# A change to a kernel

A Trainium2 kernel in raw Bass. Each change is traced through the code before it is run; then its result is given, and at the end why.

## The inputs

From the reference program:

~~~python
D_MODEL = 1024
BATCH = 1
SEQ = 512
DEPTH = 1
DEC_BATCH = 1
DEC_SEQ = 512
PAST_LEN = 128
RET_HEADS = 4
RET_DK = 128
RET_DV = 256
RET_CHUNK = 128
ATT_GROUPS = ((128, 1), (512, 4), (2048, 16))
ATT_HEADS_PER_GROUP = 8
ATT_HEADS = ATT_HEADS_PER_GROUP * len(ATT_GROUPS)
ATT_DH = 64
N_EXPERTS = 16
EC_CAPACITY_FACTOR = 2
EXPERT_HIDDEN = 2048
ROPE_THETA = 10000.0
EPS = 1e-6
N_BRANCHES = 2
RQ = RET_HEADS * RET_DK
RV = RET_HEADS * RET_DV
AQ = ATT_HEADS * ATT_DH
A_OUT = ATT_HEADS_PER_GROUP * ATT_DH
IN_COLS = 2 * RQ + 2 * RV + 3 * AQ + N_BRANCHES * D_MODEL
kernel_name = "hybrid_retention_dilated_attn_ec_moe_encoder"
_drawn_inputs = setup_inputs
def setup_inputs(seed: int = 0) -> dict:
    key = jax.random.key(seed)
    ks = jax.random.split(key, 20)
    f32 = jnp.float32
    def nrm(k, shape, scale):
        return jax.random.normal(k, shape, f32) * scale
    base_decay = jnp.log(1.0 - 2.0 ** (-5.0 - jnp.arange(RET_HEADS, dtype=f32)))
    return {
        "x_prompt": nrm(ks[0], (BATCH, SEQ, D_MODEL), 1.0),
        "x_sample": nrm(ks[1], (DEC_BATCH, DEC_SEQ, D_MODEL), 1.0),
        "norm_mix": 1.0 + nrm(ks[2], (DEPTH, D_MODEL), 0.02),
        "w_in": nrm(ks[3], (DEPTH, D_MODEL, IN_COLS), D_MODEL ** -0.5),
        "ret_log_decay_fwd": base_decay[None] * jnp.exp(nrm(ks[4], (DEPTH, RET_HEADS), 0.1)),
        "ret_log_decay_bwd": base_decay[None] * jnp.exp(nrm(ks[5], (DEPTH, RET_HEADS), 0.1)),
        "ret_norm": 1.0 + nrm(ks[6], (DEPTH, RV), 0.02),
        "w_ret_out": nrm(ks[7], (DEPTH, RV, D_MODEL), RV ** -0.5),
        "w_att_out": nrm(ks[8], (DEPTH, A_OUT, D_MODEL), A_OUT ** -0.5),
        "w_out": nrm(ks[9], (DEPTH, D_MODEL, D_MODEL), D_MODEL ** -0.5),
        "norm_ffn": 1.0 + nrm(ks[10], (DEPTH, D_MODEL), 0.02),
        "w_router": nrm(ks[11], (DEPTH, D_MODEL, N_EXPERTS), D_MODEL ** -0.5),
        "w_exp_gate": nrm(ks[12], (DEPTH, N_EXPERTS, D_MODEL, EXPERT_HIDDEN), D_MODEL ** -0.5),
        "w_exp_up": nrm(ks[13], (DEPTH, N_EXPERTS, D_MODEL, EXPERT_HIDDEN), D_MODEL ** -0.5),
        "w_exp_down": nrm(ks[14], (DEPTH, N_EXPERTS, EXPERT_HIDDEN, D_MODEL), EXPERT_HIDDEN ** -0.5),
        "norm_final": 1.0 + nrm(ks[15], (D_MODEL,), 0.02),
    }
def setup_inputs(seed=0):
    import zlib
    import numpy as np
    out = dict(_drawn_inputs(seed))
    spreads = {}
    factors = {'norm_mix': 3.18, 'ret_norm': 4.974, 'norm_ffn': 3.349, 'norm_final': 2.857}
    for name, (base, spread) in spreads.items():
        noise = np.random.default_rng([zlib.crc32(name.encode()), seed]).standard_normal(out[name].shape)
        drawn = base * np.exp(spread * noise) if base else spread * noise
        out[name] = __import__('jax').numpy.asarray(drawn.astype(out[name].dtype))
    for name, factor in factors.items():
        out[name] = (out[name] * factor).astype(out[name].dtype)
    return out
~~~

## The kernel

This version passes the check below. Parts that the changes do not touch are left out, as marked.

~~~python
from contextlib import ExitStack, contextmanager
import numpy as np
import concourse.bass as bass
from concourse import mybir
F32 = mybir.dt.float32
F32R = mybir.dt.float32r
BF16 = mybir.dt.bfloat16
F16 = mybir.dt.float16
U32 = mybir.dt.uint32
ALU = mybir.AluOpType
ACT = mybir.ActivationFunctionType
AXX = mybir.AxisListType.X
P = 128
D = 1024
KC = D // P
T = 512
NB = 2
NT = T // P
RH, RDK, RDV = 4, 128, 256
# ... lines 20 to 22 left out
CAP = 2 * T // NE
# ... lines 24 to 27 left out
NA, NBC, NC = 256, 384, 256
COLS = NC // P
UNIT = KC * NBC
HEADS_LOOP = RH - 1
PIECES = ((0, 3), (3, 6), (6, 8))
PER_HEAD = {"w": 6, "piece": 18, "proj": 24, "tr": 30, "sc": 20, "out": 6, "turn": 16, "rope": 16, "ret": 1,
            "score": 8, "step": 8, "link": 11}
PER_COL = {"w": 4, "piece": 4, "proj": 4 * COLS, "mix": COLS, "hi": COLS}
PER_BATCH = {"proj": 136, "mix": 8, "lo": 12}
HEAD_TILES = 96
# ... lines 38 to 44 stand in the diff
RAW_SLOTS, SPLIT_SLOTS = 8, 4
EARLY_SPLITS = 3
UNITS = NE * 24
START = 1
class Tally:
    def __init__(self, slots=1):
        self.slots, self.items, self.laps, self.k = slots, 0, 0, 0
    def n(self, more=0):
        return self.items + (self.k + more)
# ... lines 54 to 57 left out
    def lap(self):
# ... lines 59 to 75 left out
def head_schedule():
    order = "P S0 P D0 P P T0 S1 P U0 D1 P P T1 S2 P U1 D2 P P T2 S3 P U2 D3 P"
    tiles = [(u, i) for u in range(3) for i in range(NT)]
# ... lines 79 to 91 left out
    assert not tiles and not behind
    return out
def attention_schedule(tail):
    extra = {0: (("T", 3),), 1: (("U", 3),), 2: (("V",), ("G",)), 3: (("K", 0), ("K", 1)),
# ... lines 96 to 108 left out
def opening_schedule(follows):
    words = attention_schedule(False)
    if follows:
        with_tile = {0: (("H", 0), ("L", 1), ("N", 2), ("M", 3), ("H", 1)), 1: (("L", 2), ("N", 3), ("H", 2)),
# ... lines 113 to 120 stand in the diff
            out.extend(with_tile.get(n, ()))
            n += 1
# ... lines 123 to 129 stand in the diff
        out.extend(ahead[i:i + 1])
    out += [("D", 1, 0), *ahead[NT:NT + 1], ("M", 0), ("D", 1, 1), *ahead[NT + 1:], ("N", 0), ("M", 1), ("D", 1, 2), ("L", 0), ("N", 1), ("M", 2),
            ("D", 1, 3)]
    if last:
# ... lines 134 to 137 left out
FIRST_COLUMN = {(0, 0): (("T", 3),), (0, 1): (("U", 3), ("V",), ("G",)), (1, 0): (("K", 0), ("K", 1)),
# ... lines 139 to 148 left out
def hybrid_encoder(nc, x, w_a, w_b, w_c, w_ca, w_d, w_router, gain_c, gain_rows, decays, norm_final,
# ... lines 150 to 152 left out
    with ctx:
        base = 16512
        cursor = [base]
        def put(name, shape, dt, at=None):
# ... lines 157 to 162 left out
        ident, _, _ = put("ident", [P, P], F32)
        tables_at = cursor[0]
        rope_r, _, _ = put("rope_r", [P, NT, 2, RDK // 2], F32)
        rope_a, _, _ = put("rope_a", [P, RES, 2, DH // 2], F32)
        mask0, _, _ = put("mask0", [P, 7 * P], BF16)
        mask12, _, _ = put("mask12", [P, 2 * P], BF16)
        dist, _, _ = put("dist", [P, 2, 7 * P], F16)
        tables_end = cursor[0]
        gain, _, _ = put("gain", [P, KC], F32)
        decay_all, _, _ = put("decay_all", [P, RH, 2], F32)
        router, _, _ = put("router", [P, KC, NE], F32)
        small, small_at, _ = put("small", [P, 64], F32)
# ... lines 175 to 177 left out
        rstd = small[:, 8:12]
# ... lines 179 to 186 left out
        x_rstd = small[:, 60:64]
# ... lines 188 to 194 left out
        eps = small[:, 42:43]
        row_ms = small[:, 60:61]
        row_inv = small[:, 61:62]
        h_hi, h_at, _ = put("h_hi", [P, KC, T], F32R)
        h_lo, _, _ = put("h_lo", [P, KC, T], F32R)
        ret_t, ret_at, _ = put("ret_t", [P, KC, T], F32)
        att_t, att_at, _ = put("att_t", [P, HP, T], F32)
        xr, _, _ = put("xr", [P, NT, D], F32, at=h_at)
        gain_row, _, _ = put("gain_row", [P, D], F32, at=att_at)
        gain_ffn, _, _ = put("gain_ffn", [P, D], F32, at=att_at + 4 * D)
        w_at = cursor[0]
        w_raw = [put(f"w_raw{i}", [P, UNIT], F32)[0] for i in range(2)]
        w_hi = [put(f"w_hi{i}", [P, UNIT], F32R)[0] for i in range(2)]
        w_lo = [put(f"w_lo{i}", [P, UNIT], F32R)[0] for i in range(2)]
# ... lines 209 to 216 left out
        norm2_t, _, _ = put("norm2_t", [P, KC, P], F32, at=att_at)
        xt, _, _ = put("xt", [P, NT, D], F32, at=ret_at)
        r_lo, _, _ = put("r_lo", [P, KC, T], F32R, at=ret_at)
# ... lines 220 to 223 left out
        prob_t, prob_at, _ = put("prob_t", [P, 2, RES + 2, T], F32)
        rqk_t, _, _ = put("rqk_t", [P, 2, T], F32)
        v_r, _, _ = put("v_r", [P, NT, RDV], F32)
        swish, _, _ = put("swish", [P, NT, RDV], F32)
        rot1 = [put(f"rot1_{i}", [P, 256], F32)[0] for i in range(2)]
        rot2 = [put(f"rot2_{i}", [P, 256], F32)[0] for i in range(2)]
        v_next, _, _ = put("v_next", [P, NT - 1, P], F32)
        assert cursor[0] <= 229344, cursor[0]
        sd, _, sd_size = put("sd", [P, NT, T], F32, at=prob_at + 8192)
        decay, _, _ = put("decay", [P, 7 * P], F32, at=prob_at + 8192 + sd_size)
        cursor[0] = area
        gates, _, _ = put("gates", [P, 2, COLS, T], F32)
        a_hi, _, _ = put("a_hi", [P, HP, T], F32R)
        a_lo, _, _ = put("a_lo", [P, HP, T], F32R, at=att_at)
        r_hi, _, _ = put("r_hi", [P, KC, T], F32R)
        assert cursor[0] == prob_at + 8192
        mixed_hi, _, _ = put("mixed_hi", [P, KC, T], F32R)
        mixed_lo, _, _ = put("mixed_lo", [P, KC, T], F32R)
        assert cursor[0] <= 229344
        cursor[0] = area
        norm2, _, _ = put("norm2", [P, NT, D], F32)
        xr2, _, _ = put("xr2", [P, NT, D], F32)
        best, _, _ = put("best", [48, CAP], F32)
        best_at, _, _ = put("best_at", [48, CAP], U32)
        best_f, _, _ = put("best_f", [48, CAP], F32)
        assert cursor[0] <= area + 36864
        aff, _, _ = put("aff", [P, NT, NE], F32, at=prob_at + 8192 + 2 * 4 * KC * T)
        cursor[0] = w_at
        m_raw = [put(f"m_raw{i}", [P, MK, MN], F32)[0] for i in range(2)]
        m_gate, _, _ = put("m_gate", [P, NE], F32)
        m_index, _, _ = put("m_index", [P, NE], U32)
        gate_now, _, _ = put("gate_now", [P, 8], F32)
        index_get, _, _ = put("index_get", [P, 8], U32)
        index_add, _, _ = put("index_add", [P, 8], U32)
# ... lines 258 to 261 left out
        final_gain, _, _ = put("final_gain", [P, D], F32)
# ... lines 263 to 268 left out
        hid_hi, _, _ = put("hid_hi", [P, KC, P], F32R)
        hid_lo, _, _ = put("hid_lo", [P, KC, P], F32R)
# ... lines 271 to 280 left out
        xs, _, _ = put("xs", [P, D], F32)
        xs_hi, _, _ = put("xs_hi", [P, KC, P], F32R)
        xs_lo, _, _ = put("xs_lo", [P, KC, P], F32R)
        m_swish, _, _ = put("m_swish", [P, MN], F32)
        hid, _, _ = put("hid", [P, MN], F32)
        scaled, _, _ = put("scaled", [P, D], F32)
# ... lines 287 to 295 left out
        def sem(name):
            return ctx.enter_context(nc.semaphore(name))
# ... lines 298 to 302 left out
        s_wraw = [sem(f"weights_loaded{i}") for i in range(2)]
        s_whi = sem("weights_hi")
        s_wlo = [sem(f"weights_lo{i}") for i in range(2)]
# ... lines 306 to 308 left out
        s_tr_free = [sem(f"transposed_read{i}") for i in range(2)]
# ... lines 310 to 312 left out
        s_out_free = [sem(f"outputs_read{i}") for i in range(2)]
        s_gated = sem("outputs_gated")
        s_link = sem("vector_step_done")
# ... lines 316 to 321 stand in the diff
        s_bias = sem("half_mean_square_scaled")
        s_std = sem("deviation_ready")
        s_xn = sem("tile_normalised")
# ... lines 325 to 335 left out
        s_exp = sem("probabilities")
        s_prob = sem("probabilities_scaled")
        s_merged = sem("merged")
# ... lines 339 to 345 stand in the diff
        s_aff = sem("affinities")
        s_store_x = [sem(f"mixed_tokens_stored{i}") for i in range(NT)]
        s_store_n = [sem(f"normalised_tokens_stored{i}") for i in range(NT)]
# ... lines 349 to 351 left out
        s_mraw = [sem(f"expert_weights_loaded{i}") for i in range(RAW_SLOTS)]
# ... lines 353 to 362 left out
        s_gather = sem("tokens_gathered")
# ... lines 364 to 392 left out
        def all_read(eng, frees, t, but=0):
            done = Tally(2)
            done.items, done.laps, done.k = t.items, t.laps, t.k - but
            eng.wait_ge(frees[0], START + done.lap + done.slot)
            eng.wait_ge(frees[1], START + done.lap)
        def natural(i):
            return slice(i * P, (i + 1) * P)
        def head_rows(a):
            return slice(DH * a, DH * (a + 1))
# ... lines 402 to 404 left out
        def tile_read(eng, proj):
            eng.wait_ge(s_proj_free[proj.slot], START + proj.lap + 1)
# ... lines 407 to 415 left out
        def _(sp):
            sp.dma_start(ident[:, :], ident_c).then_inc(s_ident, 16)
            t = {"w": Tally(2)}
            w = t["w"]
            def load_unit(src, size):
                sp.wait_ge(s_wlo[w.slot], START + w.lap)
                sp.dma_start(w_raw[w.slot][:, 0:size], src).then_inc(s_wraw[w.slot], 16)
                w.k += 1
            def load_retention(h):
                for u in range(3):
                    load_unit(w_a[h, u], KC * NA)
# ... lines 427 to 441 stand in the diff
                load_retention(RH - 1)
                with rolled(sp, D // NC, t, {"w": 4}) as n:
                    load_unit(w_c[n, 0], KC * NC)
                    load_unit(w_c[n, 1], KC * NC)
                    load_unit(w_ca[n], HP * NC)
                    load_unit(w_c[n, 2], KC * NC)
                load_unit(w_d[0], KC * NC)
                load_unit(w_d[1], KC * NC)
                sp.wait_ge(s_proj, done + GATES_DONE)
                apart(sp, s_apart_sp)
                for i in range(NT):
                    sp.dma_start(xr[:, i, :], x_res[b, i]).then_inc(s_xr[i], 16)
                sp.wait_ge(s_proj, done + ATT_OUT_DONE)
                apart(sp, s_apart_sp)
                sp.dma_start(gain_ffn[:, :], gain_rows[1]).then_inc(s_gain2, 16)
                if b < NB - 1:
                    sp.dma_start(gain_row[:, :], gain_rows[0]).then_inc(s_gain, 16)
                load_unit(w_d[2], KC * NC)
                load_unit(w_d[3], KC * NC)
# ... lines 461 to 473 stand in the diff
                    .then_inc(s_mraw[raw.slot], 16)
                raw.k += 1
                unit.k += 1
# ... lines 477 to 483 left out
            def load_expert(e, last):
# ... lines 485 to 487 left out
                if not last:
# ... lines 489 to 493 left out
            with rolled(sp, NE - 1, mt, {"raw": 24, "unit": 24}) as e:
                load_expert(e, False)
            load_expert(NE - 1, True)
            sp.wait_ge(s_added, 16 * (NE - 1))
            for i in range(NB * NT):
                sp.dma_start(y_tile[i][:, :], y[P * i:P * (i + 1), :]).then_inc(s_y[i], 16)
            for i in range(NB * NT):
                sp.wait_ge(s_yout, i + 1)
                sp.dma_start(out[i // NT, i % NT], y_tile[i][:, :]).then_inc(s_stored[i % 2], 16)
            sp.wait_ge(s_rows_stored, 16)
        @block.gpsimd
        def _(pool):
            for each in primed:
                pool.sem_inc(each, START)
# ... lines 508 to 514 left out
            turn, mix, proj, w, piece = t["turn"], t["mix"], t["proj"], t["w"], t["piece"]
# ... lines 516 to 520 left out
            def split_piece(size, part):
                lo, hi = PIECES[part]
                cols = slice(size // 8 * lo, size // 8 * hi)
                piece.k += 1
                pool.wait_ge(s_whi, piece.n())
                apart(pool, s_apart_pool)
                ins = pool.tensor_tensor(w_lo[w.slot][:, cols], w_raw[w.slot][:, cols],
                                         w_hi[w.slot][:, cols].bitcast(F32), ALU.subtract)
                if hi == 8:
                    ins.then_inc(s_wlo[w.slot], 1)
                    w.k += 1
            def run(schedule, sizes=None):
                sizes = list(sizes) if sizes else None
                for what, *arg in schedule:
                    if what == "P":
                        if sizes is None or arg[0] == 0:
                            add_rotation()
                        proj.k += 1
                    if what == "W" and sizes is None:
                        piece.k += 1
                        if arg[0] == len(PIECES) - 1:
                            w.k += 1
                    elif what == "W":
# ... lines 544 to 559 stand in the diff
            def seam_step(what, arg, b):
                if what == "D":
                    half, i = arg
                    if half == 0 and i < 2:
                        w.k += 1
                        piece.k += 1
                    if half == 1:
                        tile_read(pool, proj)
                        apart(pool, s_apart_pool)
# ... lines 569 to 578 stand in the diff
                for what, *arg in opening_schedule(b > 0):
                    if what == "P":
                        run([(what, *arg)])
                    elif what == "W":
# ... lines 583 to 585 left out
                with rolled(pool, HEADS_LOOP, t, PER_HEAD):
                    run(head_schedule(), (KC * NA, KC * NA, KC * NBC))
# ... lines 588 to 590 left out
                piece.k += PER_COL["piece"] * (D // NC) + 1
# ... lines 592 to 602 left out
            for i in range(EARLY_SPLITS):
                pool.wait_ge(s_mhi, i + 1)
                pool.tensor_tensor(m_lo[i][:, :, :], m_raw[i][:, :, :], m_hi[i][:, :, :].bitcast(F32),
                                   ALU.subtract).then_inc(s_mlo, 1)
            all_stored(pool, NB)
            def gather(e, nth):
# ... lines 609 to 617 left out
                ).then_inc(s_gather, 16)
            def add(e, nth):
                pool.tensor_copy(index_add[:, 0:1], m_index[:, bass.ds(e, 1)]).then_inc(s_igot, 1)
                pool.wait_ge(s_igot, nth)
                pool.wait_ge(s_scaled, START + e + 1)
# ... lines 623 to 632 left out
            pool.wait_ge(s_gather, 16)
            gather(1, 1)
            with pool.Fori(0, NE - 2) as e:
                pool.wait_ge(s_mtr, e * 6 + 6)
                pool.wait_ge(s_gather, e * 16 + 32)
# ... lines 638 to 647 left out
            ).then_inc(s_gather, 16)
# ... lines 649 to 659 left out
        def _(pe):
            t = some("w", "proj", "tr", "sc", "out", "rope", "ret", "step")
            w, proj, tr, sc, outs = t["w"], t["proj"], t["tr"], t["sc"], t["out"]
            def project(cols, chunks, hi, lo, tokens, opening=None):
                sl = w.slot
                wh = w_hi[sl][:, 0:chunks * cols].rearrange("p (c n) -> p c n", c=chunks)
# ... lines 666 to 675 stand in the diff
                last.then_inc(s_proj, 1)
                proj.k += 1
            def project_out(half, i, mixed):
                pe.wait_ge(s_proj_free[proj.slot], START + proj.lap)
                blocks = [a[:, :].rearrange("p (k n) -> p k n", n=NC) for a in (d_hi, d_lo, last_hi, last_lo)]
                for c in range(KC):
# ... lines 682 to 688 left out
                    for n, (a, v) in enumerate(((mixed_hi, wh), (mixed_hi, wl), (mixed_lo, wh))):
                        for u, each in enumerate(v):
                            last = pe.matmul(ps_proj[:, proj.slot, 0:2 * NC] if half == 0 else
# ... lines 692 to 694 left out
                last.then_inc(s_proj, 1)
                proj.k += 1
            def project_turned(chunks, hi, lo, cc, ready=None):
                sl = w.slot
                wh = w_hi[sl][:, 0:chunks * NC].rearrange("p (c n) -> p c n", c=chunks)
                wl = w_lo[sl][:, 0:chunks * NC].rearrange("p (c n) -> p c n", c=chunks)
                pe.wait_ge(s_proj_free[proj.slot], START + proj.lap)
                for c in range(chunks):
                    if ready is not None and c in ready:
                        pe.wait_ge(s_lo, ready[c])
                    for n, (v, a) in enumerate(((wh, hi), (wl, hi), (wh, lo))):
                        last = pe.matmul(ps_proj[:, proj.slot, :], v[:, c, natural(cc)], a[:, c, :],
                                         start=c == n == 0, stop=c == chunks - 1 and n == 2)
                last.then_inc(s_proj, 1)
                proj.k += 1
            def unit_ready():
                pe.wait_ge(s_wlo[w.slot], START + w.lap + 1)
            def transposes(ins, rows=P, cols=P):
                pe.wait_ge(s_tr_free[tr.slot], START + tr.lap)
                if rows < P:
                    apart(pe, s_apart_pe)
                for j, a in enumerate(ins):
                    last = pe.transpose(ps_tr[0:cols, tr.slot, rows * j:rows * (j + 1)], a,
                                        ident[0:rows, 0:rows])
                last.then_inc(s_tr, 1)
                tr.k += 1
            def attention_step(what, arg):
# ... lines 722 to 736 left out
                elif what == "D":
# ... lines 738 to 741 left out
                    for g in (1, 2):
                        for a in range(2):
                            last = pe.matmul(ps_sc[:, a, P * (g - 1):P * g], qk_t[g][head_rows(a), 0, natural(r)],
                                             qk_t[g][head_rows(a), 1, natural(r)], start=True, stop=True)
                            if g == 2:
                                last.then_inc(s_sc, 1)
# ... lines 748 to 755 left out
                elif what == "V":
# ... lines 757 to 762 left out
                    for g in (1, 2):
                        for r in range(RES):
                            for a in range(2):
                                last = pe.matmul(ps_out[head_rows(a), a, natural(r)], v_a[g][:, r, head_rows(a)],
                                                 prob_t[:, a, RES + g - 1, natural(r)],
                                                 start=False, stop=g == 2 and r == RES - 1)
                                if g == 2 and r == RES - 1:
                                    last.then_inc(s_out, 1)
                                    outs.k += 1
            def retention_step(what, arg):
                ret = t["ret"]
                if what == "K":
# ... lines 775 to 777 left out
                    pe.wait_ge(s_sc_free[sc.slot], START + sc.lap)
# ... lines 779 to 781 left out
                elif what == "O":
# ... lines 783 to 786 left out
                    pe.wait_ge(s_out_free[outs.slot], START + outs.lap)
                    for j in range(NT):
                        last = pe.matmul(ps_out[:, outs.slot, 0:RDV], sd[:, j, natural(i)], v_r[:, j, :],
                                         start=j == 0, stop=j == NT - 1)
                    last.then_inc(s_out, 1)
# ... lines 792 to 798 left out
            turned, operand = {}, {}
            def seam_step(what, arg, b):
                i = arg[-1]
                if what == "D":
                    half = arg[0]
                    if i == 0:
                        for _ in range(2):
                            unit_ready()
                            w.k += 1
                    project_out(half, i, b * PER_BATCH["mix"])
                elif what == "H":
                    pe.wait_ge(s_xn, (b + 1) * NT + i + 1)
                    for half in range(2):
# ... lines 812 to 827 stand in the diff
                elif what == "B":
                    pe.wait_ge(s_aff, b * NT + i + 1)
                    transposes([aff[:, i, :]], cols=NE)
            def run(schedule, kind, b=None):
                for what, *arg in schedule:
                    if what == "P":
                        u, i = arg
                        opening = None
                        if kind == "open" and u == 0:
                            all_read(pe, s_tr_free, tr, but=tr.k - turned[i])
                            if i == 0:
                                opening = b
                        elif i == 0:
                            unit_ready()
                        project(NA if kind == "head" else NBC, KC, h_hi, h_lo, natural(i), opening)
# ... lines 843 to 884 left out
            for a in (best_f, best):
                pe.wait_ge(s_best, 1)
                pe.wait_ge(s_tr_free[tr.slot], START + tr.lap)
# ... lines 888 to 891 left out
            unit, slot, mtr, step = mt.values()
            def use(ps, hi, lo, chunk, first, last):
                pe.wait_ge(s_mlo, unit.n(1))
# ... lines 895 to 916 left out
            def expert_transposes(ins):
                for half in range(2):
                    if mtr.k >= 2:
                        pe.wait_ge(s_tlo, mtr.n(-1))
                    for j in range(4):
                        last = pe.transpose(ps_t[:, half, natural(j)], ins[:, natural(4 * half + j)],
                                            ident[:, :])
                    last.then_inc(s_mtr, 1)
# ... lines 925 to 928 left out
            def token_transposes(nth):
                pe.wait_ge(s_gather, nth)
# ... lines 931 to 963 left out
        def _(act):
# ... lines 965 to 967 left out
            def split_unit(size, part=None):
                lo, hi = (0, 8) if part is None else PIECES[part]
                cols = slice(size // 8 * lo, size // 8 * hi)
# ... lines 971 to 976 left out
            def split_out(n):
                act.wait_ge(s_wraw[w.slot], w.lap * 16 + 16)
                act.wait_ge(s_proj, START + began[0])
                act.activation(out_hi[n], shaped(w_raw[w.slot], n), ACT.Copy).then_inc(s_whi, 1)
# ... lines 981 to 984 left out
            def projected(dst, src):
                act.wait_ge(s_proj, START + proj.n(1))
# ... lines 987 to 993 left out
            def attention_step(what, arg, tail, opening=0):
                score = t["score"]
                if what == "R":
# ... lines 997 to 1001 left out
                    act.activation(dst[:, :, P * i:P * (i + 1)],
                                   ps_tr[:, tr.slot, 0:2 * P].rearrange("p (a n) -> p a n", a=2),
                                   ACT.Copy).then_inc(s_tr_free[tr.slot], 1)
# ... lines 1005 to 1007 left out
                elif what == "D":
                    sc.k += 2
                    for a in range(2):
                        act.wait_ge(s_sm, START + score.n(1))
# ... lines 1012 to 1014 left out
                elif what == "T":
                    r = arg[0]
                    if r == 0:
                        act.wait_ge(s_out, START + outs.n())
                    for a in range(2):
                        act.wait_ge(s_tr, tr.n(1))
                        act.activation(prob_t[:, a, 0:RES, natural(r)],
                                       ps_tr[:, tr.slot, :].rearrange("p (a n) -> p a n", a=RES),
                                       ACT.Copy).then_inc(s_tr_free[tr.slot], 1)
# ... lines 1024 to 1026 left out
                elif what == "V":
                    outs.k += 2
                    if tail:
                        all_read(act, s_proj_free, proj)
                        act.wait_ge(s_out, START + outs.n())
                        act.activation(v_a[0][:, 0:NT - 1, :], v_next[:, :, :], ACT.Copy)
            def retention_step(what, arg):
# ... lines 1034 to 1041 left out
                elif what == "O":
# ... lines 1043 to 1047 left out
                    if i == NT - 1:
                        act.wait_ge(s_rvar, ret.n(1))
                        act.activation(ret_rstd, ret_inv, ACT.Sqrt).then_inc(s_rrstd, 1)
# ... lines 1051 to 1055 left out
            def seam_step(what, arg, b):
                i = arg[-1]
                if what == "X":
# ... lines 1059 to 1062 left out
                    act.wait_ge(s_eps, 1)
                    act.wait_ge(s_xms, (b + 1) * NT + i + 1)
                    act.activation(x_ms[:, i:i + 1], x_ms[:, i:i + 1], ACT.Sqrt, bias=eps, scale=1.0 / D)\
                        .then_inc(s_xstd, 1)
                elif what == "D":
# ... lines 1068 to 1073 left out
                    cols = slice(T * half, T * (half + 1))
                    sums = half_ms if half == 0 else ms
                    act.activation(norm2[:, NORM2_PLACE[i], cols], xr2[:, i, cols], ACT.Square,
                                   accum_out=sums[:, i:i + 1]).then_inc(s_ms, 1)
                    proj.k += 1
                    if half == 1:
                        act.wait_ge(s_bias, b * NT + i + 1)
                        act.wait_ge(s_ms, (2 * b + 1) * NT + i + 1)
                        act.activation(ms[:, i:i + 1], ms[:, i:i + 1], ACT.Sqrt, bias=half_bias[:, i:i + 1],
# ... lines 1083 to 1093 stand in the diff
                        all_read(act, s_proj_free, proj)
                    for half in range(2):
                        act.wait_ge(s_tr, tr.n(1))
                        operand_hi(h_hi[:, 4 * half:4 * half + 4, natural(i)],
                                   ps_tr[:, tr.slot, :].rearrange("p (c n) -> p c n", c=4))
                        tr.k += 1
                elif what == "N":
# ... lines 1101 to 1103 left out
                    act.activation(norm2_t[:, 0:4, :], ps_tr[:, tr.slot, :].rearrange("p (c n) -> p c n", c=4),
                                   ACT.Copy).then_inc(s_tr_free[tr.slot], 1)
# ... lines 1106 to 1112 left out
            def run(schedule, kind, sizes, tail=False, b=None):
                sizes = list(sizes)
                for what, *arg in schedule:
# ... lines 1116 to 1121 left out
                    elif what == "P":
# ... lines 1123 to 1125 left out
                        if kind != "head":
                            t["turn"].k += 1
                            if (u, i) == (0, 0) and not tail:
                                act.wait_ge(s_out, START + outs.n())
# ... lines 1130 to 1139 left out
                            projected((v_r if u == 1 else swish)[:, i, :], ps_proj[:, proj.slot, 0:NA])
                        proj.k += 1
                    elif what in "RSDTUV":
                        attention_step(what, arg, tail, b if kind == "open" else 0)
# ... lines 1144 to 1149 stand in the diff
                run(opening_schedule(b > 0), "open", (bb, bb, a), b=b)
                if b == 0:
                    act.wait_ge(s_tables, 16 * n_tables)
                with rolled(act, HEADS_LOOP, t, PER_HEAD):
# ... lines 1154 to 1156 left out
                def mixed_his(first):
                    for cc in range(COLS):
                        act.wait_ge(s_merged, START + t["mix"].n(1))
# ... lines 1160 to 1200 left out
                def next_column(n, last=None):
                    for what, u, cc in column_schedule(False):
# ... lines 1203 to 1206 left out
                        if u < 2:
                            act.wait_ge(s_proj, START + proj.n(1))
# ... lines 1209 to 1222 left out
            raw, slot, unit, done, mtr, step = mt.values()
            def split_units(n=4):
                for _ in range(n):
                    act.wait_ge(s_mraw[raw.slot], raw.lap * 16 + 16)
                    if unit.k >= SPLIT_SLOTS:
                        act.wait_ge(s_used, unit.n(1 - SPLIT_SLOTS))
# ... lines 1229 to 1326 left out
        def _(dve):
# ... lines 1328 to 1334 left out
            def split_unit(size, part=None):
                lo, hi = (0, 8) if part is None else PIECES[part]
                cols = slice(size // 8 * lo, size // 8 * hi)
                dve.wait_ge(s_whi, t["piece"].n(1))
                ins = dve.tensor_tensor(w_lo[w.slot][:, cols], w_raw[w.slot][:, cols],
# ... lines 1340 to 1376 left out
            def attention_step(what, arg, att_head):
# ... lines 1378 to 1380 left out
                elif what == "S":
                    dve.wait_ge(s_tr, tr.n())
                    dve.wait_ge(s_sm, START + score.n())
# ... lines 1384 to 1393 left out
                elif what == "D":
                    dve.wait_ge(s_tr, tr.n())
                    for a in range(2):
# ... lines 1397 to 1405 left out
                        dve.tensor_scalar(shift[:, a:a + 1], top[:, 2 * a:2 * a + 1], top[:, 2 * a + 1:2 * a + 2],
                                          -DH ** -0.5, ALU.max, ALU.mult).then_inc(s_sm, 1)
# ... lines 1408 to 1412 left out
                elif what == "U":
                    r = arg[0]
                    if r == 0:
                        dve.wait_ge(s_out, START + outs.n())
                    dve.wait_ge(s_tr, tr.n(1))
                    dve.tensor_copy(prob_t[:, :, RES:RES + 2, natural(r)],
                                    ps_tr[:, tr.slot, :].rearrange("p (a g n) -> p a g n", a=2, g=2))\
                        .then_inc(s_tr_free[tr.slot], 1)
                    tr.k += 1
                elif what == "V":
                    for a in range(2):
                        dve.wait_ge(s_out, START + outs.n(1))
# ... lines 1425 to 1427 left out
            def retention_step(what, arg, ret_head):
                ret = t["ret"]
                if what == "G":
# ... lines 1431 to 1433 left out
                    dve.scalar_tensor_tensor(decay[:, :], dist[:, 0, :], decay_cur[:, 0:1], decay[:, :],
                                             ALU.mult, ALU.add).then_inc(s_dexp, 1)
                elif what == "K":
# ... lines 1437 to 1440 left out
                    at = P * (NT - 1 - j)
# ... lines 1442 to 1445 left out
                elif what == "O":
# ... lines 1447 to 1449 left out
                    dve.wait_ge(s_out, START + outs.n(1))
                    dve.tensor_tensor(swish[:, i, :], ps_out[:, outs.slot, 0:RDV], swish[:, i, :],
                                      ALU.mult).then_inc(s_gated, 1)
                    outs.k += 1
                    if i == NT - 1:
                        all_read(dve, s_out_free, outs)
                        inverse(ret_inv, ret_ms, RDV).then_inc(s_rvar, 1)
                        dve.wait_ge(s_rrstd, ret.n(1))
                        for k in range(NT):
                            last = dve.tensor_scalar(swish[:, k, :], swish[:, k, :], ret_rstd[:, k:k + 1],
                                                     None, ALU.mult)
                        last.then_inc(s_rn, 1)
                elif what == "A":
                    c = arg[0]
                    dve.wait_ge(s_tr, tr.n(1))
                    dve.tensor_copy(ret_t[:, ret_head * 2 + c, :], ps_tr[:, tr.slot, :])\
                        .then_inc(s_tr_free[tr.slot], 1)
# ... lines 1467 to 1469 left out
            def seam_step(what, arg, b):
                i = arg[-1]
                if what == "X":
# ... lines 1473 to 1478 stand in the diff
                elif what == "D":
                    half = arg[0]
                    cols = slice(T * half, T * (half + 1))
# ... lines 1482 to 1487 left out
                    else:
                        dve.wait_ge(s_ms, 2 * b * NT + i + 1)
                        dve.tensor_scalar(half_bias[:, i:i + 1], half_ms[:, i:i + 1], 1.0 / D, EPS,
                                          ALU.mult, ALU.add).then_inc(s_bias, 1)
                    dve.wait_ge(s_proj, START + proj.n(1))
                    dve.tensor_tensor(xr2[:, i, cols], ps_proj[:, proj.slot, :], xr[:, i, cols], ALU.add)\
                        .then_inc(s_proj_free[proj.slot], 1)
# ... lines 1495 to 1501 stand in the diff
                        dve.wait_ge(s_tr, tr.n(1))
                        blk = (slice(None), slice(4 * half, 4 * half + 4), natural(i))
                        operand_lo(h_lo[blk], ps_tr[:, tr.slot, :].rearrange("p (c n) -> p c n", c=4),
                                   h_hi[blk]).then_inc(s_tr_free[tr.slot], 1)
                        tr.k += 1
                elif what == "M":
                    if i == 0:
# ... lines 1509 to 1516 stand in the diff
                    dve.tensor_copy(norm2_t[:, 4:8, :],
                                    ps_tr[:, tr.slot, :].rearrange("p (c n) -> p c n", c=4))\
                        .then_inc(s_tr_free[tr.slot], 1)
# ... lines 1520 to 1523 left out
                elif what == "E":
                    dve.wait_ge(s_raff, b * NT + i + 1)
                    then(dve.reciprocal(soft_sum[:, i:i + 1], soft_sum[:, i:i + 1]))
                    dve.tensor_scalar(aff[:, i, :], aff[:, i, :], soft_sum[:, i:i + 1], None, ALU.mult)\
                        .then_inc(s_aff, 1)
                elif what == "B":
                    dve.wait_ge(s_tr, tr.n(1))
                    dve.tensor_copy(aff_pad[0][32:32 + NE, :].rearrange("n (q r) -> n r q", r=RES)[:, i, :],
                                    ps_tr[0:NE, tr.slot, 0:P]).then_inc(s_tr_free[tr.slot], 1)
                    tr.k += 1
            def run(schedule, kind, sizes, att_head, ret_head, b=None):
                sizes = list(sizes) if sizes else None
                for what, *arg in schedule:
                    if what in "XFHMNLEB" and kind == "open":
                        seam_step(what, arg, b - 1)
                    elif what == "W" and kind == "head":
                        t["piece"].k += 1
# ... lines 1541 to 1561 left out
            def operand_lo(dst, src, hi, scale=None):
                dve.wait_ge(s_hi, t["hi"].n(1))
                if scale is None:
                    ins = dve.tensor_tensor(dst, src, hi.bitcast(F32), ALU.subtract)
                else:
                    ins = dve.scalar_tensor_tensor(dst, src, scale, hi.bitcast(F32), ALU.mult, ALU.subtract)
# ... lines 1568 to 1570 left out
            dve.memset(eps, EPS).then_inc(s_eps, 1)
            a, bb = KC * NA, KC * NBC
            for b in range(NB):
# ... lines 1574 to 1584 left out
                def gated(u, cc):
                    dve.wait_ge(s_proj, START + proj.n(1))
                    dve.wait_ge(s_proj_free[proj.slot], START + proj.lap)
# ... lines 1588 to 1636 left out
            for r in range(CAP // 8):
# ... lines 1638 to 1640 left out
                ins = dve.max_index(best_at[:, eight], best[:, eight], left[:, :])
                if r < CAP // 8 - 1:
                    ins = dve.match_replace(rest[:, :], best[:, eight], left[:, :], -1.0)
# ... lines 1644 to 1658 left out
            raw, slot, unit, done, mtr, step = mt.values()
# ... lines 1660 to 1675 left out
            def part(a, half):
# ... lines 1677 to 1787 left out
def units(w):
    n, rows, cols = w.shape
    return np.ascontiguousarray(w.reshape(n, rows // P, P, cols).transpose(0, 2, 1, 3).reshape(n, P, -1))
def kernel(**inputs):
# ... lines 1792 to 1799 left out
    def cols(m, at, n):
# ... lines 1801 to 1804 left out
    w_b = units(np.stack([np.concatenate([cols(m, 512 * grp + P * h, P) for m in (xq, xk, xv)], axis=1)
# ... lines 1806 to 1812 left out
    gain_rows = np.ascontiguousarray(np.stack([np.broadcast_to(a[n].reshape(D), (P, D))
# ... lines 1814 to 1820 left out
    ins = {
# ... lines 1822 to 1829 left out
    ins = {f"in_{n}": v for n, v in ins.items()}
# ... lines 1831 to 1840 left out
~~~

## The check

Each version is built for the chip and then run in the instruction-level simulator with its race detector on. The run must end, and the outputs must be finite and agree with the reference within bounds. A version can fail by a data race, a semaphore race, a deadlock, NaN or inf, wrong values, a read of memory that it has not written, or a refusal by the build. The simulator fills memory that was never written with NaN and refuses most reads of bytes that still belong to an earlier tile.

## Change 1, to the kernel above

~~~diff
--- before.py
+++ after.py
@@ -38,7 +38,9 @@
 GATES_DONE = HEAD_TILES + (4 * (D // NC) - 2) * COLS
 ATT_OUT_DONE = GATES_DONE + COLS
 COLUMNS_DONE = ATT_OUT_DONE + COLS
-OPENING = ((0, 5), (5, 8))
+OPENING = ((0, 3), (3, 5), (5, 8))
+OPENING_ENGINE = ("pool", "dve", "pool")
+FIRST_LOAD = 5
 NORM2_PLACE = (0, 3, 1, 2)
 MK = 2
 MN = 1024
@@ -113,8 +115,8 @@
                      2: (("L", 3), ("H", 3)), 3: (("E", 0), ("E", 1)),
                      4: (("E", 2), ("E", 3), ("B", 0), ("B", 1)), 5: (("B", 2), ("B", 3))}
     else:
-        with_tile = {0: (("X", 0), ("F", 0), ("X", 1), ("H", 0), ("F", 1), ("X", 2), ("H", 1)),
-                     1: (("X", 3), ("H", 2)), 2: (("H", 3),)}
+        with_tile = {0: (("X", 0), ("F", 0), ("F", 1), ("H", 0), ("F", 2), ("X", 1), ("X", 2), ("X", 3)),
+                     1: (("H", 1),), 2: (("H", 2),), 3: (("H", 3),)}
     out, n = [], 0
     for word in words:
         if word[0] == "P":
@@ -123,7 +125,7 @@
         out.append(word)
     return out
 def closing_schedule(last):
-    ahead = () if last else (("X", 0), ("X", 1), ("X", 2), ("X", 3), ("F", 0), ("F", 1))
+    ahead = () if last else (("X", 0), ("X", 1), ("X", 2), ("X", 3), ("F", 0), ("F", 1), ("F", 2))
     out = []
     for i in range(NT):
         out.append(("D", 0, i))
@@ -316,6 +318,7 @@
         s_gain = sem("gain_row_loaded")
         s_gain2 = sem("second_gain_row_loaded")
         s_eps = sem("epsilon_ready")
+        s_warm = sem("roots_table_loaded")
         s_xms = sem("token_mean_square_ready")
         s_xstd = sem("token_deviation_ready")
         s_ms = sem("mean_square_ready")
@@ -339,7 +342,8 @@
         s_gate = sem("first_gates_ready")
         s_mixed = sem("mixed_operand_ready")
         s_n2 = sem("router_tile_normalised")
-        s_fpiece = sem("first_unit_piece_split")
+        s_wfirst = sem("first_unit_part_loaded")
+        s_fpiece = [sem(f"first_unit_piece_split{i}") for i in range(len(OPENING) - 1)]
         s_logit = sem("logits_done")
         s_max = sem("logits_maximum")
         s_raff = sem("router_exponentials")
@@ -427,15 +431,24 @@
             def load_attention(h):
                 for u in range(3):
                     load_unit(w_b[h, u], KC * NBC)
-            def load_tokens(b):
-                for i in range(NT):
+            def load_tokens(b, tiles):
+                for i in tiles:
                     sp.dma_start(xt[:, i, :], x_res[b, i]).then_inc(s_x[i], 16)
-                    if b == 0 and i == 1:
-                        sp.dma_start(gain_row[:, :], gain_rows[0]).then_inc(s_gain, 16)
-            load_tokens(0)
+            def load_first_unit():
+                sp.wait_ge(s_wlo[w.slot], START + w.lap)
+                part = FIRST_LOAD * NBC
+                sp.dma_start(w_raw[w.slot][:, 0:part], w_b[0, 0][:, 0:part]).then_inc(s_wfirst, 16)
+                sp.dma_start(w_raw[w.slot][:, part:KC * NBC], w_b[0, 0][:, part:KC * NBC]).then_inc(s_wraw[w.slot], 16)
+                w.k += 1
+            load_tokens(0, range(1))
+            sp.dma_start(gain_row[:, :], gain_rows[0]).then_inc(s_gain, 16)
             for b in range(NB):
                 done = START + b * PER_BATCH["proj"]
-                load_attention(0)
+                load_first_unit()
+                if b == 0:
+                    load_tokens(0, range(1, NT))
+                load_unit(w_b[0, 1], KC * NBC)
+                load_unit(w_b[0, 2], KC * NBC)
                 with rolled(sp, HEADS_LOOP, t, {"w": 6}) as h:
                     load_retention(h)
                     load_attention(h + 1)
@@ -461,13 +474,15 @@
                 if b < NB - 1:
                     sp.wait_ge(s_proj, done + COLUMNS_DONE)
                     apart(sp, s_apart_sp)
-                    load_tokens(b + 1)
+                    load_tokens(b + 1, range(NT))
             sp.wait_ge(s_proj, START + NB * PER_BATCH["proj"])
             sp.dma_start(final_gain[:, :], norm_final).then_inc(s_final_gain, 16)
             mt = {"raw": Tally(RAW_SLOTS), "unit": Tally()}
             def load_expert_unit(src):
                 raw, unit = mt["raw"], mt["unit"]
                 if unit.k >= RAW_SLOTS:
+                    if unit.k == RAW_SLOTS:
+                        sp.wait_ge(s_gather, 16)
                     sp.wait_ge(s_mlo, unit.n(1 - RAW_SLOTS))
                     apart(sp, s_apart_sp)
                 sp.dma_start(m_raw[raw.slot][:, :, :], src.rearrange("(c p) n -> p c n", p=P))\
@@ -544,16 +559,20 @@
                         split_piece(sizes[0], arg[0])
                         if arg[0] == len(PIECES) - 1:
                             sizes.pop(0)
-            def opening_piece(part):
+            def opening_piece(part, batch):
                 lo, hi = OPENING[part]
                 cols = slice(NBC * lo, NBC * hi)
                 piece.k += 1
+                if OPENING_ENGINE[part] != "pool":
+                    return
+                if part == len(OPENING) - 1:
+                    pool.wait_ge(s_fpiece[1], batch + 1)
                 pool.wait_ge(s_whi, piece.n())
                 apart(pool, s_apart_pool)
                 ins = pool.tensor_tensor(w_lo[w.slot][:, cols], w_raw[w.slot][:, cols],
                                          w_hi[w.slot][:, cols].bitcast(F32), ALU.subtract)
-                if part == 0:
-                    ins.then_inc(s_fpiece, 1)
+                if part < len(OPENING) - 1:
+                    ins.then_inc(s_fpiece[part], 1)
                 else:
                     ins.then_inc(s_wlo[w.slot], 1)
                     w.k += 1
@@ -569,10 +588,10 @@
                         pool.dma_start(y_res[b, i], xr2[:, i, :]).then_inc(s_store_x[i], 16)
                     proj.k += 1
                 elif what == "F":
-                    opening_piece(arg[0])
+                    opening_piece(arg[0], b + 1)
                 elif what == "M":
                     i = arg[0]
-                    pool.wait_ge(s_n2, b * NT + i + 1)
+                    pool.wait_ge(s_n2, 2 * (b * NT + i + 1))
                     apart(pool, s_apart_pool)
                     pool.dma_start(normed_res[b, i], norm2[:, NORM2_PLACE[i], :]).then_inc(s_store_n[i], 16)
             for b in range(NB):
@@ -666,10 +685,11 @@
                 wl = w_lo[sl][:, 0:chunks * cols].rearrange("p (c n) -> p c n", c=chunks)
                 pe.wait_ge(s_proj_free[proj.slot], START + proj.lap)
                 for c in range(chunks):
-                    if opening is not None and c == 0:
-                        pe.wait_ge(s_fpiece, opening + 1)
-                    elif opening is not None and c == OPENING[1][0]:
-                        unit_ready()
+                    for k, (at, _) in enumerate(OPENING):
+                        if opening is not None and c == at and k < len(OPENING) - 1:
+                            pe.wait_ge(s_fpiece[k], opening + 1)
+                        elif opening is not None and c == at:
+                            unit_ready()
                     for n, (a, v) in enumerate(((hi, wh), (hi, wl), (lo, wh))):
                         last = pe.matmul(ps_proj[:, proj.slot, 0:cols], a[:, c, tokens], v[:, c, :],
                                          start=c == n == 0, stop=c == chunks - 1 and n == 2)
@@ -812,16 +832,17 @@
                         transposes([xt[:, i, natural(4 * half + j)] for j in range(4)])
                     turned[i] = tr.k
                 elif what == "N":
-                    pe.wait_ge(s_n2, b * NT + i + 1)
                     for half in range(2):
+                        pe.wait_ge(s_n2, 2 * (b * NT + i) + half + 1)
                         transposes([norm2[:, NORM2_PLACE[i], natural(4 * half + j)] for j in range(4)])
                     operand[i] = tr.k
                 elif what == "L":
-                    all_read(pe, s_tr_free, tr, but=tr.k - operand[i])
                     if i == 0:
                         all_read(pe, s_sc_free, sc)
                         all_read(pe, s_out_free, outs)
                     for c in range(KC):
+                        if c % 4 == 0:
+                            all_read(pe, s_tr_free, tr, but=tr.k - operand[i] + 1 - c // 4)
                         last = pe.matmul(logits[i], norm2_t[:, c, :], router[:, c, :],
                                          start=c == 0, stop=c == KC - 1)
                     last.then_inc(s_logit, 1)
@@ -1083,11 +1104,14 @@
                                        scale=1.0 / D).then_inc(s_std, 1)
                 elif what == "F":
                     lo, hi = OPENING[i]
-                    act.wait_ge(s_wraw[w.slot], w.lap * 16 + 16)
+                    if hi <= FIRST_LOAD:
+                        act.wait_ge(s_wfirst, 16 * (b + 2))
+                    else:
+                        act.wait_ge(s_wraw[w.slot], w.lap * 16 + 16)
                     act.wait_ge(s_proj, START + began[0])
                     act.activation(w_hi[w.slot][:, NBC * lo:NBC * hi], w_raw[w.slot][:, NBC * lo:NBC * hi], ACT.Copy)\
                         .then_inc(s_whi, 1)
-                    if i == 1:
+                    if i == len(OPENING) - 1:
                         w.k += 1
                 elif what == "H":
                     if i == 0:
@@ -1144,6 +1168,8 @@
                     elif what in "GKOA":
                         retention_step(what, arg)
                 assert not sizes
+            act.wait_ge(s_eps, 1)
+            act.activation(x_rstd[:, 0:1], eps, ACT.Sqrt).then_inc(s_warm, 1)
             for b in range(NB):
                 began[0] = proj.n()
                 a, bb, c = KC * NA, KC * NBC, KC * NC
@@ -1473,6 +1499,7 @@
                     dve.wait_ge(s_xstd, (b + 1) * NT + i + 1)
                     if i == 0:
                         dve.wait_ge(s_gain, 16 * (b + 2))
+                        dve.wait_ge(s_warm, 1)
                     then(dve.reciprocal(x_rstd[:, i:i + 1], x_ms[:, i:i + 1]))
                     dve.scalar_tensor_tensor(xt[:, i, :], xt[:, i, :], x_rstd[:, i:i + 1], gain_row[:, :],
                                              ALU.mult, ALU.mult).then_inc(s_xn, 1)
@@ -1495,7 +1522,12 @@
                     proj.k += 1
                 elif what == "F":
                     t["piece"].k += 1
-                    if i == 1:
+                    if OPENING_ENGINE[i] == "dve":
+                        cols = slice(NBC * OPENING[i][0], NBC * OPENING[i][1])
+                        dve.wait_ge(s_whi, t["piece"].n())
+                        dve.tensor_tensor(w_lo[w.slot][:, cols], w_raw[w.slot][:, cols],
+                                          w_hi[w.slot][:, cols].bitcast(F32), ALU.subtract).then_inc(s_fpiece[i], 1)
+                    if i == len(OPENING) - 1:
                         w.k += 1
                 elif what == "H":
                     for half in range(2):
@@ -1509,8 +1541,10 @@
                         dve.wait_ge(s_gain2, 16 * (b + 1))
                     dve.wait_ge(s_std, b * NT + i + 1)
                     then(dve.reciprocal(rstd[:, i:i + 1], ms[:, i:i + 1]))
-                    dve.scalar_tensor_tensor(norm2[:, NORM2_PLACE[i], :], xr2[:, i, :], rstd[:, i:i + 1],
-                                             gain_ffn[:, :], ALU.mult, ALU.mult).then_inc(s_n2, 1)
+                    for half in range(2):
+                        cols = slice(T * half, T * (half + 1))
+                        dve.scalar_tensor_tensor(norm2[:, NORM2_PLACE[i], cols], xr2[:, i, cols], rstd[:, i:i + 1],
+                                                 gain_ffn[:, cols], ALU.mult, ALU.mult).then_inc(s_n2, 1)
                 elif what == "N":
                     tr.k += 1
                     dve.wait_ge(s_tr, tr.n(1))
~~~

### Trace

1. Hunks in order.
- Constants: `OPENING` gets three parts (0-3, 3-5, 5-8), with `OPENING_ENGINE` = pool, dve, pool and `FIRST_LOAD` = 5.
- `with_tile` for batch 0: X0, F0, F1, H0, F2, X1-X3 before tile 0, then H1, H2, H3 before tiles 1, 2, 3.
- `closing_schedule`: F2 appended to `ahead`.
- Semaphores: `s_warm`, `s_wfirst`, and `s_fpiece` becomes a list of two.
- SP: the first unit's load splits into columns 0:1920 and 1920:3072, token loads are reordered, and the expert loader waits on `s_gather`.
- Pool: `opening_piece` takes a batch, and M waits on doubled `s_n2`.
- PE: three waits in `project`, per-half waits in N and L.
- ACT: F picks its wait, and a warm-up Sqrt goes into `x_rstd[:, 0:1]`.
- DVE: waits `s_warm`, performs F1's subtract, and M writes two halves.

2. Piece accounting. Could any engine miscount `s_whi`? ACT increments once per F. Pool does `piece.k += 1` before its early return, and DVE does `t["piece"].k += 1` before its engine test. Batch 0's opening has F0, F1, F2 once each. In the closing, `ahead[NT:NT+1]` is F0 and `ahead[NT+1:]` is F1, F2. With `follows` true the opening has no F. All engines therefore count three per batch. `w.k` moves at `len(OPENING) - 1` on ACT and DVE, and pool moves it in the `else` reached by part 2 alone.

3. First load, batch 0. SP waits `s_wlo[0]` at START (the `primed` loop on pool performs `sem_inc(each, START)`), then issues two disjoint DMAs. F0 and F1 end at 3 and 5, both within `FIRST_LOAD`, so ACT waits `16 * (b + 2)`. DVE's opening call passes `b - 1`. With -1, ACT's wait is 16, met only by the complete first DMA. F2 waits `s_wraw[0]` at 16, the second DMA. The separate semaphores matter because DMA completion is not ordered between transfers. 5*384 = 1920, so the split falls on a chunk boundary of the `(c n)` layout.

4. First load, batch 1. The closing of batch 0 passes b = 0, so the wait is 32. Units per batch are 3 + 18 + 3 + 16 + 4 = 44, so the unit returns to slot 0 at lap 22. SP waits `START + w.lap`, meaning unit 42's subtraction is over. Pool passes `b + 1`. The dispatch of F in pool's opening is left out; the existing M formula needs b - 1 there, so batch 0 would give 0.

5. Can SP refill `w_raw[0]` while DVE still reads chunks 3-5? The next load into slot 0 waits `s_wlo[0]`, which pool's F2 raises. Before that subtract stands `pool.wait_ge(s_fpiece[1], batch + 1)`, and DVE's F1 raises that semaphore at completion. Values are 1 in batch 0 and 2 in batch 1. Pool's own F0 covers the same cores' partitions as F2, since every operand spans partitions 0-127, so each core takes them in order.

6. DVE writes `w_lo[0]` columns 1152:1920, formerly pool's work. Is that ordered after PE's old reads? DVE waits `s_whi` at its piece count. ACT's F increment comes behind `act.wait_ge(s_proj, START + began[0])`, the guard that already protects `w_hi`. PE's reads precede that value, and DVE inherits the order. Where `began` is updated in the closing is left out, but the columns are the same whole unit as before.

7. PE consumption. At c = 0, k = 0 waits `s_fpiece[0]`. At c = 3, k = 1 waits `s_fpiece[1]`. At c = 5, k = 2 fails the first test and takes `unit_ready()`. Tiles 1-3 follow on PE and inherit these waits. Each hi chunk is covered too, since each subtract followed ACT's copy of that chunk. Chunks 0:3, 3:5 and 5:8 leave no gap.

8. Does the new order produce a cycle in batch 0? SP: x0, gain, both parts, x1-x3, then unit 1. ACT: X0, F0, F1, H0, F2, X1-X3. DVE: X0, F1's subtract, H0, X1-X3. Pool: F0, then F2, which needs ACT's F2 and DVE's F1. PE: H0, then tile 0. H0 needs only DVE's X0, and nothing before F2 waits on tile 0. SP's unit 2 waits for F2, after x1-x3 are already issued. Each H precedes its tile and each X its H.

9. Closing cycle check. DVE runs D(1,0), M0, D(1,1), F1. Pool waits for `s_fpiece[1]` only after its D(1,1) store. DVE's M0 needs ACT's `s_std`, and ACT needs DVE's bias and `xr2` additions, all earlier in the list. SP's load needs unit 42's subtraction, which precedes F0 in the schedule. No edge returns from pool's F2 to DVE's F1.

10. The warm-up. `eps` is memset by DVE and ACT waits `s_eps`. It writes small column 60, and DVE's first reciprocal of the same column waits `s_warm` at 1. `s_eps` is raised before DVE's loop, so the waits are not circular. The value is finite and then overwritten.

11. `s_n2` now gains 2 per tile. For b = 0, i = 0 PE waits 1 and 2, and pool waits 2. For i = 3 PE waits 7 and 8, pool 8. For b = 1, i = 0 PE waits 9 and 10. DVE raises them in order, and half 0 writes columns 0:512, exactly what the first four transposes read. Pool's DMA waits for both halves.

12. L starts earlier. With `operand[i]` = K, the c = 0 wait covers K-1 transposes, including half 0, which ACT copies into `norm2_t[:, 0:4]`. The c = 4 wait covers K, including DVE's copy into 4:8. For L1 in the next opening, H0 adds 2 to `tr.k`, so `but` is 3 and then 2: the same target.
Could the next tile overwrite `norm2_t` early? Copies wait for transposes issued after L. The TensorE page of the Trainium skill states that matmuls complete in program order, so L's reads are done.

13. `norm2_t` and `gain_row` both start at `att_at`. Could N0's half-0 copy overwrite `gain_row` while X3 reads it? X3 precedes M0 on DVE, M0's first half raises `s_n2`, PE waits for it, and ACT follows PE through `s_tr`. The half split keeps this chain.

14. Expert loads. At unit 8 SP waits `s_gather` at 16. Does gather 0 need unit 8? Pool's early splits use units 0-2, and `all_stored` waits on stores. PE's `best` transposes precede the expert units. Some of gather 0's inputs are left out, but none printed waits for a ninth raw unit. The second gather is issued after `pool.wait_ge(s_gather, 16)`, so its partial increments cannot satisfy this wait. Repetition in a rolled body would be met at once.

15. Weighing: no fault was found in the printed lines. The riskiest new access is DVE's read of `w_raw` and write of `w_lo` for part 1, beside pool's parts. It is closed by `pool.wait_ge(s_fpiece[1], batch + 1)` before the `s_wlo` increment and by `dve.wait_ge(s_whi, t["piece"].n())`. The left-out `began` and routing lines leave modest doubt. The forecast is a pass.

Verdict before the run: it passes the check (chance of passing: 84 in 100).

### Result

The version passed the check. It also gave the right result on a Trainium2 chip.

## Why change 1 passed

A near version failed with a data race:

~~~text
RaceCondition: Single-core race (core 0)
WRITE(w_raw0_68) without proper synchronization with prior op READ(w_raw0_68) which is DVE instruction #5, but this WRITE is only synchronized with DVE instructions through #4. The current op is SDMA packets on HWDGE queue of SP (qSPDynamicHW) engines 0,1,2,3,4,5,6,7,8,9,10,11,12,13,14,15 (#9 on engine 0).
Prior Instruction I-9567 : DVE TensorTensor wait:S[weights_hi]>=2 out=[dt.float32r@w_lo0_72_set+1152:[[3072, 128], [1, 768]]] in=[dt.float32@w_raw0_68_set+1152:[[3072, 128], [1, 768]], dt.float32@w_hi0_70_set+1152:[[3072, 128], [1, 768]]] op=AluOpType.subtract  update:S[first_unit_piece_split1]++1
[cut]
~~~

From that version to this one:

~~~diff
--- before.py
+++ after.py
@@ -560,5 +560,5 @@
                         if arg[0] == len(PIECES) - 1:
                             sizes.pop(0)
-            def opening_piece(part):
+            def opening_piece(part, batch):
                 lo, hi = OPENING[part]
                 cols = slice(NBC * lo, NBC * hi)
@@ -566,4 +566,6 @@
                 if OPENING_ENGINE[part] != "pool":
                     return
+                if part == len(OPENING) - 1:
+                    pool.wait_ge(s_fpiece[1], batch + 1)
                 pool.wait_ge(s_whi, piece.n())
                 apart(pool, s_apart_pool)
@@ -587,5 +589,5 @@
                     proj.k += 1
                 elif what == "F":
-                    opening_piece(arg[0])
+                    opening_piece(arg[0], b + 1)
                 elif what == "M":
                     i = arg[0]
~~~

The weak place is slot 0's `w_raw`, now read by two subtracting engines but released by one increment. SP refills it after `sp.wait_ge(s_wlo[w.slot], START + w.lap)`. For the opening unit Pool alone raises that semaphore, at part 2, while DVE subtracts part 1.

`pool.wait_ge(s_fpiece[1], batch + 1)`, executed before that last subtract, makes the release cover DVE's read: 1 in batch 0, 2 in batch 1. The argument `b + 1` supplies `batch`, which is 0 and then 1.

The near version differs only in lacking this wait and its argument. Its message names an SP DMA writing `w_raw0` against a DVE subtract at `+1152`, `[1, 768]`. These are 3 * 384 and 2 * 384, which is part 1, with `S[weights_hi]>=2` and the update of `first_unit_piece_split1`. The DMA is ordered after DVE only through #4, and the read is #5. The DMA is likely the third attention unit, the first refill of slot 0; the message does not name the source line.

The kernel before the change had Pool subtract both opening parts, so its final increment covered every subtracting read.

The rule comes from the code and the message: a release that is all the refill waits for must follow every reader's completion, and Pool's progress says nothing of a DVE read that Pool has not waited for, directly or through another engine.

The trace in hindsight. The forecast was right. Step 5 decided it: it asked whether SP could refill `w_raw[0]` under DVE's read and quoted the wait whose absence raced in the near version. 

Steps 4 and 6 rest on left-out lines: pool's dispatch of F in the opening, and where `began` is updated in the closing. Step 3 takes ACT's batch argument from DVE's call, since ACT's dispatch is left out. Step 14 leaves some inputs of gather 0 unseen. The passing run settles these doubts for this check: the waits were met and no race was reported. The chip run gave the right result too.

To carry over. When part of a buffer's reading moves to another engine, check that the engine raising the buffer's release semaphore first waits for the new reader, with the right count in each batch.
